# A change to a kernel

A Trainium2 kernel in raw Bass. Each change is traced through the code before it is run; then its result is given, and at the end why.

## The inputs

From the reference program:

~~~python
D_MODEL = 1024
BATCH = 1
SEQ = 512
DEPTH = 1
CHUNK = 64
MIX_WIDTH = D_MODEL
CONV_W = MIX_WIDTH // 2
LRU_W = MIX_WIDTH - CONV_W
N_CONV_HEADS = 8
N_LRU_HEADS = 8
CONV_HD = CONV_W // N_CONV_HEADS
LRU_HD = LRU_W // N_LRU_HEADS
SHORT_CONV_K = 3
LRU_CONV_K = 4
LRU_C = 8.0
N_IN = 3 * CONV_W + 2 * LRU_W
PEER_HEADS = 8
PEER_TOPK = 16
N_KEYS = 128
N_EXPERTS = N_KEYS * N_KEYS
PEER_DK = 128
PEER_DK_HALF = PEER_DK // 2
PEER_BLOCK = 128
EPS = 1e-6
Q_BLOCK = 128
A_HEADS = 8
A_HEAD_DIM = 64
A_WIDTH = A_HEADS * A_HEAD_DIM
B_HEADS = 8
B_Q_RANK = 256
B_KV_RANK = 128
B_NOPE = 64
B_ROPE = 32
B_V_DIM = 64
B_WIDTH = B_HEADS * B_V_DIM
ROPE_BASE = 10000.0
FFN_HIDDEN = 2816
NORM_EPS = 1e-6
NEG_INF = -1e30
IN_SIZES = (A_WIDTH, A_WIDTH, A_WIDTH, A_HEADS, B_Q_RANK, B_KV_RANK, B_ROPE, D_MODEL, D_MODEL)
IN_WIDTH = 3 * A_WIDTH + A_HEADS + B_Q_RANK + B_KV_RANK + B_ROPE + 2 * D_MODEL
_drawn_inputs = setup_inputs
def setup_inputs(seed=0):
    out = dict(first_inputs(seed))
    for name, value in second_inputs(seed + 1).items():
        if name != "x":
            out[name + "_2"] = value
    return out
def setup_inputs(seed=0):
    import zlib
    import numpy as np
    out = dict(_drawn_inputs(seed))
    spreads = {}
    factors = {'norm1_g': 4.772,
     'conv_b_b': 2.77,
     'b_r': 8.0,
     'b_i': 8.0,
     'gn_a': 8.0,
     'gn_b': 8.0,
     'norm2_g': 6.252,
     'norm_mix_g_2': 3.368,
     'q_a_norm_g_2': 8.0,
     'kv_a_norm_g_2': 8.0,
     'b_gate_2': 8.0,
     'norm_ffn_g_2': 6.956}
    for name, (base, spread) in spreads.items():
        noise = np.random.default_rng([zlib.crc32(name.encode()), seed]).standard_normal(out[name].shape)
        drawn = base * np.exp(spread * noise) if base else spread * noise
        out[name] = __import__('jax').numpy.asarray(drawn.astype(out[name].dtype))
    for name, factor in factors.items():
        out[name] = (out[name] * factor).astype(out[name].dtype)
    return out
~~~

## The kernel

This version passes the check below. Parts that the changes do not touch are left out, as marked.

~~~python
import math
from contextlib import ExitStack
import numpy as np
import concourse.bass as bass
from concourse import mybir
F32 = mybir.dt.float32
F32R = mybir.dt.float32r
I32 = mybir.dt.int32
U32 = mybir.dt.uint32
ALU = mybir.AluOpType
ACT = mybir.ActivationFunctionType
AX_X = mybir.AxisListType.X
P = 128
T = 512
D = 1024
KD = D // P
TB = T // P
# ... lines 18 to 20 left out
HEADS = 8
# ... lines 22 to 24 left out
N_KEYS = 128
# ... lines 26 to 68 left out
def two_pi_parts(scale, bits, n):
    rest, parts = 2 * math.pi * scale, []
# ... lines 71 to 79 left out
    def inc(self, key):
        self.count += self.step
        if self.counting:
            assert key not in self.values, key
            self.values[key] = self.count
        assert self.values[key] == self.count, key
        return self.sem, self.step
# ... lines 87 to 139 left out
def build(nc, a, out_cols, values, counting):
    with ExitStack() as ctx:
        def sb(name, shape, dt=F32, scope=ctx):
            return scope.enter_context(nc.sbuf_tensor(name, shape, dt))
# ... lines 144 to 162 left out
        zeros_stored = [signal(f"zeros{tb}_stored", 16) for tb in range(SCATTERED)]
# ... lines 164 to 169 left out
        x_put_aside = [signal(f"x{k}_put_aside", 16) for k in range(KD)]
        x_returned = [signal(f"x{k}_returned", 16) for k in range(KD)]
        gate_stored = [signal(f"gate{i}_stored", 16) for i in range(4)]
# ... lines 173 to 177 left out
        q_rot_landed = [signal(f"q_rot{i}_landed", 16) for i in range(2)]
        k_twice = [signal(f"k_twice{i}_landed", 16) for i in range(2)]
        out_stored = signal("out_stored", 16)
        banks = Banks([ctx.enter_context(nc.psum_tensor(f"bank{i}", [P, T], F32)) for i in range(N_BANKS)])
        stat_bank = ctx.enter_context(nc.psum_tensor("bank_stat", [P, T], F32))
        columns = sb("columns", [P, N_COLUMNS])
        consts = sb("consts", [P, N_CONSTS])
        scope = ExitStack()
# ... lines 186 to 191 stand in the diff
        scope = ExitStack()
        latent_kv_hi = sb("latent_kv_hi", [P, T], F32R, scope)
        latent_kv_lo = sb("latent_kv_lo", [P, T], F32R, scope)
        scope.close()
        v_b_lo = sb("v_b_lo", [P, TB, 512], F32R)
        ada = sb("ada", [P, 48])
        gain2 = sb("gain2", [P, KD])
        ada_sum = sb("ada_sum", [P, 48])
# ... lines 200 to 204 left out
        zeros = sb("zeros", [P, P])
        gain_mix = sb("gain_mix", [P, KD])
        gate_bias = sb("gate_bias", [P, 16])
        table = sb("rotation_table", [P, T])
# ... lines 209 to 211 left out
        scope = ExitStack()
# ... lines 213 to 238 left out
        scope.close()
        scope = ExitStack()
        hidden = [sb(f"hidden{i}", [P, GROUP, T], F32, scope) for i in range(2)]
        route = ExitStack()
# ... lines 243 to 265 left out
        keys = stage[1][:].rearrange("p g j t -> p (g j t)")[:, 0:HEADS * N_KEYS].rearrange("p (h n) -> p h n", h=HEADS)
        route.close()
# ... lines 268 to 273 left out
        scope.close()
# ... lines 275 to 280 left out
        att = ExitStack()
        h_scale = sb("h_scale", [P, T], F32, att)
        ident_r = sb("ident_r", [P, P], F32R, att)
        causal_r = sb("causal_r", [P, P], F32R, att)
        pick_r = sb("pick_r", [P, HEADS], F32R, att)
        bias_r = sb("key_bias", [P, T], F32R, att)
        stats = sb("att_stats", [P, 64, 3], F32, att)
        k_rot = sb("k_rot", [P, T], F32R, att)
        cosine = sb("cosine", [P, T], F32, att)
        scope = ExitStack()
        v_a_hi = sb("v_a_hi", [P, TB, 512], F32R, scope)
# ... lines 292 to 307 stand in the diff
        small = sb("small", [P, T], F32, early)
        qk = sb("qk", [P, 2, T], F32, early)
        k_turned = sb("k_turned", [P, 2, T], F32, early)
        forget_rows = sb("forget", [P, 5, T], F32, early)
        early.close()
        prob_hi = [sb(f"prob_hi{i}", [P, 13, P], F32R, scope) for i in range(2)]
        prob_lo = [sb(f"prob_lo{i}", [P, 13, P], F32R, scope) for i in range(2)]
        early = ExitStack()
        k_mask = sb("k_mask", [TB, T], F32, early)
        early.close()
        early = ExitStack()
        rot_hi = sb("rot_hi", [P, 2, T], F32R, early)
# ... lines 320 to 330 stand in the diff
        att.close()
        forget = forget_rows[0:HEADS]
        latent_hi = [latent_q_hi[:, 0, :], latent_q_hi[:, 1, :], latent_kv_hi[:]]
# ... lines 334 to 342 stand in the diff
        scope = ExitStack()
        f_hi = sb("ffn_hi", [P, FFN_TILES, T], F32R, scope)
        f_lo = sb("ffn_lo", [P, FFN_TILES, T], F32R, scope)
        silu = sb("silu", [P, 2, T], F32, scope)
        ffn_scale = sb("ffn_scale", [P, T], F32, scope)
        scope.close()
        def const(name):
# ... lines 350 to 366 left out
        ADA_AT = {column: j for j, column in enumerate(ADA_ORDER) if column is not None}
        ADA_BEFORE = {j: max([i for i in range(j) if ADA_ORDER[i] is not None], default=None) for j in range(48)}
# ... lines 369 to 376 left out
        def beside_u(g):
            return KEPT <= g < N_GROUPS - 1
        STEPS = HEADS * TB // 2 + 3
        GATE_AT = [{2 * n: [(n, 0)] for n in range(8)}, {}]
        for n in range(8):
            GATE_AT[0][2 * n + 1] = [(n, 1)]
        for n in range(9, 16):
# ... lines 384 to 392 stand in the diff
            return slice(64 * (h % 2), 64 * (h % 2) + 64)
        def lo_rows(h):
            return hi_rows(h + 1)
        UNITS = [(kind, h, i) for kind in (0, 1) for h in range(HEADS) for i in range(TB)]
        block_over = {}
        ROUTED_AT = [[None] * HEADS + list(range(ROUTE_STEPS - HEADS))]
        for tb in range(1, TB):
# ... lines 400 to 415 left out
        def tensor():
            M = nc.tensor
            def take(key):
                bank = banks.take(key)
                before = banks.before(key)
                for done in (act, dve):
                    if before in done:
                        M.wait_ge(*done[before])
                return bank
            def partial(key, bank, n, m_hi, m_lo, tiles, start, stop, ready=None):
                hi, lo = w_hi[n % SPLIT], w_lo[n % SPLIT]
                M.wait_ge(*hi_done[n])
                for i, (c, k) in enumerate(tiles):
                    if ready:
                        for done in ready(k):
                            M.wait_ge(*done)
# ... lines 432 to 456 left out
            def spread(key, at, expanded_values=None):
                bank = take(key)
                for tb in range(TB):
                    r = rms[:, at + tb:at + tb + 1].broadcast_to([P, P]) if expanded_values is None \
# ... lines 461 to 500 left out
            for k in range(KD):
                for done in ready(k):
                    M.wait_ge(*done)
# ... lines 504 to 564 left out
            for h in range(HEADS + 1):
                if h < HEADS:
                    product(("q", h), BLOCK_AT["w_q", h], h_hi_tiles, h_lo_tiles, h_ready("h2") if h == 0 else None)
                if h:
                    M.wait_ge(*act["q", h - 1])
                    if h == 1:
                        M.wait_ge(*keys_landed["keys"])
                    for c in range(2):
                        bank = take(("score", h - 1, c))
                        for tb in range(TB):
                            ins = M.matmul(bank[:, tb * N_KEYS:(tb + 1) * N_KEYS],
                                           q_tile[64 * c:64 * c + 64, (h - 1) % 2, tb * P:(tb + 1) * P],
                                           keys[64 * c:64 * c + 64, h - 1, :], start=True, stop=True)
# ... lines 578 to 611 left out
            product(("latent", 0), BLOCK_AT["w_latent2", 0], h_hi_tiles, h_lo_tiles)
# ... lines 613 to 619 left out
            product(("latent", 1), BLOCK_AT["w_latent2", 1], h_hi_tiles, h_lo_tiles)
            M.wait_ge(*dve["x2_both"])
            spread("h_scale", 8)
            product(("latent", 2), BLOCK_AT["w_latent2", 2], h_hi_tiles, h_lo_tiles)
# ... lines 624 to 630 left out
            def queries(n):
                names = [("q_nope", p) for p in range(4)] if n == 0 else [("q_rope", 0), ("q_swap", 0), ("q_rope", 1), ("q_swap", 1)]
                b = BLOCK_AT["w_q_up", n]
                M.wait_ge(*hi_done[b])
                M.wait_ge(*lo_done(b))
                for key in names:
                    take(key)
                    at = key[1] if n == 0 else key[1] + (2 if key[0] == "q_swap" else 0)
                    for k in range(2):
                        ins = latent_product(key, b, k * 512 + at * P, k, k, k == 0, k == 1)
                    ins.then_inc(*pe.inc(key))
                block_over[b] = names[-1]
            for n in range(8):
                if n == 6:
                    M.wait_ge(*act["latent_hi", 1])
                    M.wait_ge(*dve["latent_lo", 1])
                    queries(1)
# ... lines 648 to 658 left out
            for n in range(4):
# ... lines 660 to 662 left out
                for kk in range(2):
                    k = 2 * n + kk
                    for tb, bank in enumerate(taken):
                        w = slice(kk * 512, kk * 512 + 512)
                        t = slice(tb * P, tb * P + P)
# ... lines 668 to 671 left out
            def keys_and_values(part):
                b = BLOCK_AT["w_kv_up", 0]
                M.wait_ge(*hi_done[b])
                M.wait_ge(*lo_done(b))
                if part == 0:
                    for p in range(HEADS // 2):
                        take(("kb", p))
                        latent_product(("kb", p), b, p * P, 0, 2, True, True).then_inc(*pe.inc(("kb", p)))
                else:
                    for tb in range(TB):
                        bank = take(("vb", tb))
                        t = slice(tb * P, tb * P + P)
                        three(bank[:], latent_kv_hi[:, t], latent_kv_lo[:, t], w_hi[b % SPLIT][:, 512:], w_lo[b % SPLIT][:, 512:],
                              True, True).then_inc(*pe.inc(("vb", tb)))
                    block_over[b] = ("vb", TB - 1)
            def gate_part(n, half):
# ... lines 688 to 695 left out
                for k in range(6) if half == 0 else range(6, KD):
                    M.matmul(stat_bank[:], hi[:, k * P:(k + 1) * P], h_lo[:, k, :], start=k == 0, stop=False)
                    M.matmul(stat_bank[:], hi[:, k * P:(k + 1) * P], h_hi[:, k, :], start=False, stop=False)
                if half == 1:
                    M.wait_ge(*lo_done(b))
                    for k in range(KD):
                        ins = M.matmul(stat_bank[:], lo[:, k * P:(k + 1) * P], h_hi[:, k, :], start=False, stop=k == KD - 1)
                    ins.then_inc(*pe.inc(("gates", n)))
# ... lines 704 to 710 stand in the diff
                    M.wait_ge(*act["constants"])
                    M.wait_ge(*dve["qk_lo", 7])
                    M.wait_ge(*dve["bias_lo"])
                if u == HEADS * TB:
                    M.wait_ge(*dve["k_rot_lo"])
                if kind == 1 and i == 0:
                    M.wait_ge(*dve["kb", p])
                    M.wait_ge(*dve["q_nope", p])
                    M.wait_ge(*q_rot_landed[h // 4][h // 4])
# ... lines 720 to 728 stand in the diff
                        ins = M.matmul(bank[:, n - P:n], ident_r[:], causal_r[:], start=False, stop=True)
                    else:
                        ins = M.matmul(bank[:, 0:n], q_rot(h)[0:MASKED, q], k_rot[0:MASKED, 0:n], start=False, stop=True)
                    ins.then_inc(*pe.inc(("att", u + e)))
            def turn(u):
                kind, h, i = UNITS[u]
                bank = take(("att_turn", u))
                M.wait_ge(*pool["att_prob", u])
# ... lines 737 to 739 left out
            def att_values(head_no):
# ... lines 741 to 746 left out
                pair = slice((h // 2) * P, (h // 2) * P + P)
                for kb in range(TB):
                    blocks = slice(4 * kb, 3 * kb + TB)
# ... lines 750 to 763 left out
            for kind in range(2):
                for step in range(STEPS):
# ... lines 766 to 768 left out
                    if kind == 0 and step == STEPS - 3:
                        keys_and_values(0)
# ... lines 771 to 773 left out
                    if kind == 1 and step == STEPS - 3:
                        spread("final", 0)
                    if kind == 1 and STEPS - 3 <= step < STEPS - 1:
                        branch("branch_a", step - (STEPS - 3), 0)
                    if step < STEPS - 3:
                        score(s)
                    if 2 <= step < STEPS - 1:
# ... lines 781 to 791 stand in the diff
                branch("branch_b", k, 8)
            for k in range(KD):
                product(("out2", k), BLOCK_AT["w_out2", k], tiles_of(merged_hi), tiles_of(merged_lo),
                        (lambda n: [act["merged_hi", n], dve["merged_lo", n]]) if k == 0 else None)
            for f in range(FFN_TILES):
                product(("ffn_gate", f), BLOCK_AT["w_ffn_gate", f], h_hi_tiles, h_lo_tiles, h_ready("h4") if f == 0 else None)
                if f == 0:
# ... lines 799 to 821 left out
        def scalar():
# ... lines 823 to 835 left out
            def root(key, at, n, width):
                S.activation(rms[:, at:at + n], stat_bank[:, at:at + n], ACT.Sqrt, bias=col("eps"),
                             scale=1.0 / width).then_inc(*act.inc(key))
# ... lines 839 to 892 left out
            for c in range(4):
                S.activation(u_fac[:, c, :], r_gate[:, c, :], ACT.Tanh, scale=decay[:, c:c + 1]).then_inc(*act.inc(("tanh", c)))
                S.wait_ge(*act["tanh", c])
                S.activation(r_gate[:, c, :], r_gate[:, c, :], ACT.Exp, scale=minus_decay[:, c:c + 1]) \
# ... lines 897 to 919 left out
            def head_expand(tiles):
                for c in tiles:
# ... lines 922 to 930 left out
                    S.activation(expanded[c % 2][:].rearrange("p (n d) -> p n d", d=HEAD_DIM),
                                 rms[:, at:at + 8].unsqueeze(2).broadcast_to([P, 8, HEAD_DIM]), ACT.Copy) \
# ... lines 933 to 1046 left out
            for i, g in enumerate(MIX_ORDER):
# ... lines 1048 to 1051 left out
                for k in range(KD):
# ... lines 1053 to 1055 left out
                    if i == len(MIX_ORDER) - 2 and k == KD - 1:
                        S.wait_ge(*dve["angle"])
                        S.activation(table[:], table[:], ACT.Sin).then_inc(*act.inc("sine"))
                    if i == len(MIX_ORDER) - 1:
# ... lines 1060 to 1062 left out
                        S.activation(h_hi[:, k, :], x[:, k, :], ACT.Copy, scale=gain_mix[:, k:k + 1]) \
                            .then_inc(*act.inc(("h3_hi", k)))
                        for s in range(2):
# ... lines 1066 to 1068 left out
                            S.activation(scaled[:, s, :] if first else square[:, s, :], x[:, k, :], ACT.Square,
                                         scale=col("final", k) if s else 1.0).then_inc(*act.inc(("x2_square", s, k)))
# ... lines 1071 to 1077 left out
            S.activation(r_new, r_new, ACT.Sqrt, bias=col("eps"), scale=1.0 / D).then_inc(*act.inc("x2_new"))
# ... lines 1079 to 1082 left out
            for t in range(2):
                S.wait_ge(*dve["latent", t])
                S.activation(square[:, t, :], latent[:, t, :], ACT.Square).then_inc(*act.inc(("latent_square", t)))
            def hi_of_latent(n):
                S.wait_ge(*dve["latent_scaled", n])
                if n == 2:
                    for k in range(4, KD):
                        S.wait_ge(*x_put_aside[k][k])
                S.activation(latent_hi[n], temporary(n % 2), ACT.Identity, bias=0.0).then_inc(*act.inc(("latent_hi", n)))
            def copy(key, dst, src, wait, scale=1.0):
                S.wait_ge(*wait)
                S.activation(dst, src, ACT.Copy, scale=scale).then_inc(*act.inc(key))
            for n in range(8):
                split_hi(BLOCK_AT["w_qk2", n] + 3)
                if n == 0:
                    S.wait_ge(*pe["q_sum"])
                    root("q_root", 12, TB, 2 * P)
                    S.wait_ge(*dve["latent", 2])
                    S.activation(square[:, 0, :], latent[:, 2, :], ACT.Square).then_inc(*act.inc(("latent_square", 2)))
# ... lines 1102 to 1108 left out
                for e in range(2):
                    h = 2 * (n % 4) + e
                    copy(("qk_hi", n) if e else ("qk_hi_even", n), (query if n < 4 else key_hi)[hi_rows(h), h, :],
                         qk[hi_rows(h), n % 2, :], dve["qk", n], ATT_SCALE_A if n < 4 else 1.0)
                if n >= 6:
                    copy(("rot_hi", n - 6), rot_hi[:, n - 6, :], turned_queries[n - 6][:, 0, :], dve["turned", n - 6], ATT_SCALE_B)
# ... lines 1115 to 1125 left out
                split_hi(BLOCK_AT["w_v2", n] + 3)
            copy("bias_hi", bias_r[0:HEADS, :], forget[:, 4, :], dve["key_bias"])
            for tb in range(TB):
                copy(("va", tb), v_a_hi[:, tb, :], banks["va", tb][:],
                     pe["va_block", 3], r_both[:, tb:tb + 1])
            split_hi(BLOCK_AT["w_gates2", 1] + 1)
            def keys_hi(pairs):
                for p in pairs:
# ... lines 1134 to 1141 stand in the diff
                for p in range(4):
                    for h in (2 * p, 2 * p + 1):
                        copy(("q_nope", p) if h % 2 else ("q_nope_even", p), query[hi_rows(h), h, :], banks["q_nope", p][hi_rows(h), :],
                             pe["q_nope", p], ATT_SCALE_B)
            def gate_2(n):
                S.wait_ge(*dve["gates", n])
                S.activation(gate_tile(n), gate_tile(n), ACT.Tanh, bias=gate_bias[:, n:n + 1], scale=0.5).then_inc(*act.inc(("gate_2", n)))
            def exponent(u):
# ... lines 1150 to 1154 left out
                S.activation(prob[u % 4][:, 0:n], banks["att", u][:, 0:n], ACT.Exp, bias=stats[:, u, 0:1],
                             accum_out=stats[:, u, 1:2]).then_inc(*act.inc(("att", u)))
# ... lines 1157 to 1162 left out
            def att_copy(head_no):
                kind, h = divmod(head_no, HEADS)
                r, tile = hi_rows(h), 4 * kind + h // 2
                if head_no == 0:
                    S.wait_ge(*rot_stored["masks"])
                if head_no < 14:
                    copy(("att_values", head_no), att_whole[tile][r, :], banks["att_values", head_no][r, :], pe["att_values", head_no])
                else:
                    copy(("att_hi", head_no), att_hi[r, tile, :], banks["att_values", head_no][r, :], pe["att_values", head_no])
            def att_tiles_hi(tiles):
                for tile in tiles:
                    copy(("att_hi_tile", tile), att_hi[:, tile, :], att_whole[tile], pe["gates", 15])
            for kind in range(2):
                for step in range(STEPS):
# ... lines 1177 to 1195 left out
                            split_hi(BLOCK_AT["w_gates2", n + 1] + 1)
                        elif n == 7:
                            split_hi(BLOCK_AT["w_kv_up", 0] + 1)
                        elif n == 15:
                            split_hi(BLOCK_AT["w_branch_a", 0] + 1)
                        else:
                            split_hi(BLOCK_AT["w_gates2", n + 1] + 1)
                    if kind == 0 and step == STEPS - 3:
# ... lines 1204 to 1210 stand in the diff
                    if kind == 1 and step == STEPS - 3:
                        S.wait_ge(*dve["gates", 15])
                        copy("final", final_rstd[:], banks["final"][:], pe["final"])
# ... lines 1214 to 1220 stand in the diff
                split_hi(BLOCK_AT["w_branch_b", m2] + 3)
                for n in range(2):
                    k = 2 * m2 + n
                    S.wait_ge(*dve["merged", k])
                    S.activation(merged_hi[:, k, :], merged[:, k, :], ACT.Copy, scale=0.5).then_inc(*act.inc(("merged_hi", k)))
            for k in range(KD):
                split_hi(BLOCK_AT["w_out2", k] + 3)
                S.wait_ge(*dve["x3", k])
                S.activation(h_hi[:, k, :], x[:, k, :], ACT.Copy, scale=col("norm_ffn", k)).then_inc(*act.inc(("h4_hi", k)))
# ... lines 1230 to 1252 left out
        def vector():
# ... lines 1254 to 1279 left out
            def ada_tile(j):
                V.wait_ge(*ada_landed[ada_slot(j)][j])
                if ADA_BEFORE[j] is not None:
                    V.wait_ge(*dve["ada", ADA_BEFORE[j]])
                V.tensor_tensor_reduce(out=ada_scratch[:], in0=ada_raw[ada_slot(j)], in1=c_act[:], scale=1.0, scalar=0.0,
# ... lines 1285 to 1294 left out
            def low(key, dst, tmp, hi, shift=None):
                if shift is None:
# ... lines 1297 to 1444 left out
            def add_to_x(k, product, key, gate=None, done=None):
                V.wait_ge(*pe[done or product])
                if gate is None:
# ... lines 1448 to 1476 left out
            def lockstep(*chains):
# ... lines 1478 to 1485 left out
                for done in before:
                    V.wait_ge(*done)
            def top16(src, value, at, removed):
                return [lambda: V.max(value[:, 0:8], src),
                        lambda: V.max_index(at[:, 0:8], value[:, 0:8], src),
                        lambda: V.match_replace(src, value[:, 0:8], src, removed),
                        lambda: V.max(value[:, 8:16], src),
                        lambda: V.max_index(at[:, 8:16], value[:, 8:16], src)]
            def sums_of(dst, h):
                return lambda: V.tensor_tensor(dst, top_s[:, h, 0, :].unsqueeze(2).broadcast_to([P, TOPK, TOPK]),
                                               top_s[:, h, 1, :].unsqueeze(1).broadcast_to([P, TOPK, TOPK]), ALU.add)
            top_f = top_s
            def route_tokens(tb):
# ... lines 1499 to 1513 left out
                for c in range(2):
                    for q in range(2):
                        hs = slice(4 * q, 4 * q + 4)
                        chain(V.tensor_tensor(sums16[:].rearrange("p h a b -> p (h a) b"),
                                              half_f[:, c, hs, :].rearrange("p h s -> p (h s)").unsqueeze(2)
                                              .broadcast_to([P, 4 * TOPK, TOPK]),
                                              const("iota16").unsqueeze(1).broadcast_to([P, 4 * TOPK, TOPK]), ALU.is_equal))
                        chain(V.tensor_tensor(sums16[:], sums16[:], top_f[:, hs, c, :].unsqueeze(2)
                                              .broadcast_to([P, 4, TOPK, TOPK]), ALU.mult))
# ... lines 1523 to 1526 left out
                V.tensor_tensor(w, best[:], best[:, :, 0:1].broadcast_to([P, HEADS, TOPK]), ALU.subtract) \
# ... lines 1528 to 1544 left out
                chain(V.tensor_tensor(w_out, w, total[:, 1, :].unsqueeze(2).broadcast_to([P, HEADS, TOPK]), ALU.mult), ("routed", tb))
                yield
            def make_hot(tb, quad):
# ... lines 1548 to 1556 left out
                V.tensor_tensor(hot[:], placed[:, 0, t0:t0 + 4].unsqueeze(2).broadcast_to([P, 4, P]),
                                const("iota").unsqueeze(1).broadcast_to([P, 4, P]), ALU.is_equal) \
# ... lines 1559 to 1608 left out
            def table_steps():
                V.wait_ge(*position_landed["position"])
                yield chain(V.tensor_copy(table[:], position[:]))
                yield chain(V.tensor_scalar(table[:], table[:], col("inv_freq"), None, ALU.mult))
                rounder = 1.5 * 2.0 ** 23
                for scale, parts in ((256.0, two_pi_parts(256.0, 10, 5)), (1.0, two_pi_parts(1.0, 14, 2))):
                    yield chain(V.tensor_scalar(turns[:], table[:], 1.0 / (2 * math.pi * scale), rounder, ALU.mult, ALU.add))
                    yield chain(V.tensor_scalar(turns[:], turns[:], -rounder, None, ALU.add))
                    for part in parts:
                        yield chain(V.scalar_tensor_tensor(table[:], turns[:], -part, table[:], ALU.mult, ALU.add))
                yield chain(V.tensor_scalar(table[:], table[:], col("phase"), None, ALU.add))
                yield chain(V.tensor_scalar(turns[:], table[:], math.pi, -2 * math.pi, ALU.is_gt, ALU.mult))
                yield chain(V.tensor_tensor(table[:], table[:], turns[:], ALU.add))
                yield chain(V.tensor_scalar(table[:], table[:], 3.1415925, -3.1415925, ALU.min, ALU.max), "angle")
# ... lines 1623 to 1640 left out
            chain(V.tensor_scalar(table[:], table[:], col("sign"), None, ALU.mult), "table")
# ... lines 1642 to 1664 left out
            for t in range(3):
                scaled_product(latent[:, t, :], ("latent", t))
                dve.also(("latent", t), ("latent", t))
# ... lines 1668 to 1671 left out
            V.tensor_tensor(k_turned[64:96, 0, :], small[64:96, :], table[64:96, :], ALU.mult).then_inc(*dve.inc("k_cosine"))
            V.tensor_tensor(k_turned[64:96, 1, :], small[96:128, :], table[96:128, :], ALU.mult).then_inc(*dve.inc("k_sine"))
# ... lines 1674 to 1679 left out
            def latent_scaled(t, spread):
                if t == 2:
                    V.wait_ge(*dve["latent_lo", 0])
                V.scalar_tensor_tensor(temporary(t % 2), latent[:, t, :], col("q_norm", t) if t < 2 else col("kv_norm"),
                                       banks[spread][:], ALU.mult, ALU.mult).then_inc(*dve.inc(("latent_scaled", t)))
            def latent_lo_part(t):
                V.wait_ge(*act["latent_hi", t])
                low(("latent_lo", t), latent_lo[t], temporary(t % 2), latent_hi[t])
            def low_of_scaled(key, dst, src, scale, hi, wait):
                V.wait_ge(*wait)
                V.scalar_tensor_tensor(dst, src, scale, hi.bitcast(F32), ALU.mult, ALU.subtract).then_inc(*dve.inc(key))
# ... lines 1691 to 1700 stand in the diff
            for n in range(8):
                split_lo(BLOCK_AT["w_qk2", n] + 2)
# ... lines 1703 to 1708 stand in the diff
                        V.wait_ge(*pe["q_swap", j])
                        V.tensor_tensor(turned[:, 1, :], banks["q_swap", j][:], table[:], ALU.mult).then_inc(*dve.inc(("q_swap", j)))
                        V.wait_ge(*dve["q_swap", j])
                        V.tensor_tensor(turned[:, 0, :], turned[:, 0, :], turned[:, 1, :], ALU.add).then_inc(*dve.inc(("turned", j)))
                if n >= 2:
                    V.wait_ge(*dve["qk_lo", n - 2])
                scaled_product(qk[:, n % 2, :], ("qk", n))
                if n:
# ... lines 1717 to 1737 left out
            rot_low(1)
            V.wait_ge(*act["k_rot_hi"])
            low("k_rot_lo", k_rot[64:96, :], k_turned[0:32, 0, :], k_rot[0:32, :])
            for n in range(4):
                split_lo(BLOCK_AT["w_v2", n] + 2)
                for _ in range(4):
                    next(forgetting, None)
            for _ in forgetting:
# ... lines 1746 to 1753 stand in the diff
            split_lo(BLOCK_AT["w_gates2", 0] + 1)
            def keys_lo(pairs):
                for p in pairs:
                    lows_of_heads(("kb", p), p, banks["kb", p], 1.0, act["kb", p], True)
            def values_lo():
                V.wait_ge(*pe["vb", TB - 1])
                for tb in range(TB):
                    V.wait_ge(*act["vb", tb])
                    low(("vb", tb), v_b_lo[:, tb, :], banks["vb", tb][:], v_b_hi[:, tb, :])
            def queries_lo():
# ... lines 1764 to 1772 stand in the diff
                n = (UNITS[u][2] + 1) * P
                V.wait_ge(*pe["att", u])
                V.tensor_reduce(stats[:, u, 0:1], banks["att", u][:, 0:n], AX_X, ALU.max, negate=True) \
                    .then_inc(*dve.inc(("att_max", u)))
            def reciprocal(u):
                V.wait_ge(*act["att", u])
                V.reciprocal(stats[:, u, 2:3], stats[:, u, 1:2]).then_inc(*dve.inc(("att_sum", u)))
# ... lines 1780 to 1785 left out
            def att_low(head_no):
                r, tile = hi_rows(head_no), 4 + head_no % HEADS // 2
# ... lines 1788 to 1790 left out
            def att_tiles_lo(tiles):
                for tile in tiles:
                    V.wait_ge(*act["att_hi_tile", tile])
                    low(("att_lo_tile", tile), att_lo[:, tile, :], att_whole[tile], att_hi[:, tile, :])
# ... lines 1795 to 1799 left out
            for kind in range(2):
                for step in range(STEPS):
# ... lines 1802 to 1810 left out
                    if kind == 0 and step == STEPS - 3:
                        keys_lo((0, 1))
# ... lines 1813 to 1815 left out
                    if kind == 0 and step == STEPS - 3:
                        keys_lo((2, 3))
# ... lines 1818 to 1821 left out
                    for n, half in GATE_AT[kind].get(step, ()):
                        if half == 0:
                            split_lo((BLOCK_AT["w_kv_up", 0] if n == 7 else BLOCK_AT["w_branch_a", 0] if n == 15 else
                                      BLOCK_AT["w_gates2", n + 1]) + 1)
                        elif n == 7:
                            split_lo(BLOCK_AT["w_gates2", 8] + 1)
                    if kind == 0 and step == STEPS - 3:
# ... lines 1829 to 1842 stand in the diff
                    k = 2 * m2 + n
                    if k:
                        branch_a_out(k)
            def merged_low(k):
                V.wait_ge(*act["merged_hi", k])
                V.scalar_tensor_tensor(merged_lo[:, k, :], merged[:, k, :], 0.5, merged_hi[:, k, :].bitcast(F32),
                                       ALU.mult, ALU.subtract).then_inc(*dve.inc(("merged_lo", k)))
# ... lines 1850 to 1887 left out
            for m in range(KD):
                split_lo(BLOCK_AT["w_ffn_down", m, 2] + 2)
                add_to_x(m, ("down", m), ("x4", m), done=("down", m, 2))
# ... lines 1891 to 1895 left out
        def gpsimd():
            G = nc.gpsimd
            split = [0]
            def split_lo(limit):
                while split[0] < min(limit, len(PLAN)):
                    n = split[0]
                    if n in POOL_LOW:
                        w = block_width(n)
                        G.wait_ge(*hi_done[n])
                        G.tensor_tensor(w_lo[n % SPLIT][:, 0:w], w_raw[n % RAW][:, 0:w], w_hi[n % SPLIT][:, 0:w].bitcast(F32),
                                        ALU.subtract).then_inc(*lo_pool.inc(n))
                    split[0] += 1
            def x_adds(name, k, ready):
                if k == 1:
                    G.wait_ge(*act[name + "_square", 0])
                if 1 < k < KD - 1:
                    G.wait_ge(*pool[name + "_added", k - 1])
                if 0 < k < KD - 1:
                    G.wait_ge(*ready)
                    G.tensor_tensor(scaled[:, 0, :], scaled[:, 0, :], square[:, k % 2, :], ALU.add) \
                        .then_inc(*pool.inc((name + "_added", k)))
            G.memset(zeros[:], 0.0).then_inc(*pool.inc("zeros"))
            split_lo(1)
            G.memset(padded[:, :, 0:3], 0.0).then_inc(*pool.inc("pad"))
            for i in range(8):
                split_lo(i + 2)
            G.memset(conv_pad[:, :, 0:2], 0.0).then_inc(*pool.inc("conv_pad"))
            for i in range(8, 18):
                split_lo(i + 2)
            def head_lo(c):
                G.wait_ge(*act["y_hi", c])
                G.tensor_tensor(y_lo[c], temporary(c), y_hi[c].bitcast(F32), ALU.subtract).then_inc(*pool.inc(("y_lo", c)))
# ... lines 1928 to 1940 left out
            for tb in range(SCATTERED):
                G.wait_ge(*zeros_stored[tb][N_GROUPS - 1])
                G.wait_ge(*dve["routed", tb])
                for h in range(HEADS):
                    if h:
                        G.wait_ge(*scattered[tb, h - 1, TOPK - 1])
                    for n in range(TOPK):
                        c = h * TOPK + n
                        G.indirect_dma_start(out=coef_store[:], out_offset=bass.IndirectOffsetOnAxis(ap=place_at[:, tb, c:c + 1], axis=0),
                                             in_=share[:, tb, c:c + 1], in_offset=None, compute_op=ALU.add) \
                            .then_inc(*scattered.inc((tb, h, n)))
            G.wait_ge(*scattered[SCATTERED - 1, HEADS - 1, TOPK - 1])
            G.wait_ge(*stage_stored[0][T // TOK - 2])
            G.wait_ge(*stage_stored[1][T // TOK - 1])
            def load_group(i):
                if i < len(MIX_ORDER):
                    g = MIX_ORDER[i]
                    if i >= 2:
                        G.wait_ge(*dve["mix_lo", MIX_ORDER[i - 2], GROUP - 1])
                    G.dma_start(weight[g % 2][:].rearrange("p s j t -> p (s j t)"),
                                coefs[g].rearrange("p s j t -> p (s j t)")).then_inc(*weight_landed[g % 2].inc(g))
                    if g < KEPT:
                        G.wait_ge(*hidden_stored[g % 2][g, HALF])
                        G.dma_start(hidden[g % 2][:], hidden_store[g]).then_inc(*hidden_landed[g % 2].inc(g))
            load_group(0)
            load_group(1)
            G.dma_start(position[:], a["positions"]).then_inc(*position_landed.inc("position"))
            for i in range(2, len(MIX_ORDER)):
                load_group(i)
            last = MIX_ORDER[-1]
            for k in range(KD - 1):
                for s in range(2):
                    if k:
                        G.wait_ge(*act["x2_square", s, k])
                        if k > 1:
                            G.wait_ge(*pool["x2_added", s, k - 1])
# ... lines 1977 to 1982 stand in the diff
                G.wait_ge(*dve["att_sum", u])
                G.tensor_scalar(p, p, stats[:, u, 2:3], None, ALU.mult).then_inc(*pool.inc(("att_prob", u)))
            for m2 in range(4):
                split_lo(BLOCK_AT["w_branch_a", m2] + 2)
            for m2 in range(4):
                split_lo(BLOCK_AT["w_branch_b", m2] + 2)
            for k in range(KD):
                x_adds("x3", k, act["x3_square", k])
            for f in range(FFN_TILES):
                G.wait_ge(*act["silu", f])
                if f == 0:
                    G.wait_ge(*act["ffn_scale"])
                G.tensor_tensor(silu[:, f % 2, :], silu[:, f % 2, :], ffn_scale[:], ALU.mult).then_inc(*pool.inc(("silu", f)))
            for m in range(KD):
                x_adds("x4", m, act["x4_square", m])
        def sync():
# ... lines 1999 to 2015 left out
            def store_zeros():
                if zeroed[0] < SCATTERED * N_GROUPS:
                    tb, g = divmod(zeroed[0], N_GROUPS)
                    Y.dma_start(coefs[g, :, 8 * tb:8 * tb + 8].rearrange("p s j t -> p s (j t)"),
                                zeros[:].unsqueeze(1).broadcast_to([P, P // TOK, P])).then_inc(*zeros_stored[tb].inc(g))
# ... lines 2021 to 2042 left out
            for i in range(8, 20):
                load_weights(i + 5)
                if i == 8:
                    Y.wait_ge(*pool["zeros"])
# ... lines 2047 to 2057 left out
            Y.dma_start(keys, a["keys"]).then_inc(*keys_landed.inc("keys"))
# ... lines 2059 to 2086 left out
            for k in range(KD):
                load_weights(BLOCK_AT["expert_v", last * KD + k] + 5)
                Y.wait_ge(*dve["x2", last, k])
                Y.dma_start(x_store[:, k, :], x[:, k, :]).then_inc(*x_put_aside[k].inc(k))
# ... lines 2091 to 2093 left out
            Y.wait_ge(*dve["table"])
            for n in range(4):
                Y.dma_start(cosine[32 * n:32 * n + 32, :], table[64:96, :]).then_inc(*cosine_landed.inc(n))
# ... lines 2097 to 2099 left out
            Y.dma_start(table[64:96, :], table[96:128, :]).then_inc(*sine_landed.inc("sine"))
            def keys_twice(kind):
                for part in range(2):
                    Y.dma_start(key_hi[lo_rows(part), part::2, :].bitcast(F32), key_hi[hi_rows(part), part::2, :].bitcast(F32)) \
                        .then_inc(*k_twice[part].inc(kind))
            def store_gate(n):
                Y.wait_ge(*act["gate_2", n])
                Y.dma_start(gate_store[:, n, :], gate_tile(n)).then_inc(*gate_stored[n % 4].inc(n))
# ... lines 2108 to 2111 left out
            for n in range(4):
                r = slice(32 * n, 32 * n + 32)
# ... lines 2114 to 2116 left out
            Y.dma_start(rot_store[96:MASKED, :, :], a["mask_rows"][:, 0, :].unsqueeze(1).broadcast_to([TB, HEADS, T])) \
# ... lines 2118 to 2131 left out
            Y.wait_ge(*pe["att", 2 * HEADS * TB - 1])
            for n in range(12, 16):
                Y.wait_ge(*gate_stored[n % 4][n])
# ... lines 2135 to 2155 left out
def constant_matrices():
    r = np.arange(P)
    m = {
# ... lines 2159 to 2161 left out
        "iota": np.broadcast_to(r[None, :], (P, P)),
        "causal": np.where(r[None, :] <= r[:, None], 0.0, NEG),
        "pick": (r[:, None] % 32 == np.arange(HEADS)[None, :]) & (r[:, None] < 64),
        "iota16": np.broadcast_to(np.arange(16)[None, :], (P, 16)),
    }
    return np.concatenate([m[n].astype(np.float32) for n, _ in CONSTS], axis=1)
def lay_out(i):
# ... lines 2169 to 2174 left out
    forget_col = np.zeros((P, 1), f32)
# ... lines 2176 to 2193 left out
    out["c_rows"] = np.broadcast_to(i["c"][0], (P, D))
# ... lines 2195 to 2199 left out
    gates = np.zeros((P, 2, 4, P), f32)
    for g, name in enumerate(("w_r", "w_i")):
        for h in range(HEADS):
            r = slice(64 * (h % 2), 64 * (h % 2) + 64)
            gates[r, g, h // 2, r] = i[name][0, h]
    out["w_lru_gates"] = gates
    out["keys"] = i["sub_keys"][0].transpose(1, 3, 0, 2).reshape(P, HEADS, N_KEYS)
# ... lines 2207 to 2211 left out
    small = np.concatenate([fa, np.zeros((D, 56), f32), kr, kr[:, half:], kr[:, :half]], axis=1)
# ... lines 2213 to 2232 left out
    out["positions"] = np.broadcast_to(i["positions_2"][0], (P, T))
# ... lines 2234 to 2248 left out
~~~

## The check

Each version is built for the chip and then run in the instruction-level simulator with its race detector on. The run must end, and the outputs must be finite and agree with the reference within bounds. A version can fail by a data race, a semaphore race, a deadlock, NaN or inf, wrong values, a read of memory that it has not written, or a refusal by the build. The simulator fills memory that was never written with NaN and refuses most reads of bytes that still belong to an earlier tile.

## Change 1, to the kernel above

~~~diff
--- before.py
+++ after.py
@@ -186,6 +186,9 @@
         x = sb("residual", [P, KD, T], F32, scope)
         scope.close()
         scope = ExitStack()
+        turned_tiles = sb("turned_queries", [P, 4, T], F32, scope)
+        scope.close()
+        scope = ExitStack()
         v_a_lo = sb("v_a_lo", [P, TB, 512], F32R, scope)
         scope.close()
         q_rot_b = sb("q_rot_b", [P, 4, T], F32R)
@@ -292,16 +295,17 @@
         scope.close()
         q_rot_a = sb("q_rot_a", [P, 4, T], F32R, att)
         scope = ExitStack()
-        gate_tiles = sb("gate_tiles", [P, 4, T], F32, scope)
+        latent_q_hi = sb("latent_q_hi", [P, 2, T], F32R, scope)
+        latent_q_lo = sb("latent_q_lo", [P, 2, T], F32R, scope)
         scope.close()
         v_b_hi = sb("v_b_hi", [P, TB, 512], F32R, att)
         scope = ExitStack()
         query = sb("queries", [P, HEADS, T], F32R, scope)
         key_hi = sb("keys_hi", [P, HEADS, T], F32R, scope)
-        key_lo = sb("keys_lo", [P, 4, T], F32R, scope)
+        key_lo = sb("keys_lo", [P, HEADS, T], F32R, scope)
         scope.close()
         gates = sb("gates", [P, 16, T], F32, att)
-        sb("keys_rest", [P, 4, T], F32, att)
+        keys_rest = sb("keys_rest", [P, HEADS, T], F32, att)
         scope = ExitStack()
         early = ExitStack()
         latent = sb("latent", [P, 3, T], F32, early)
@@ -320,11 +324,6 @@
         rot_lo = sb("rot_lo", [P, 2, T], F32R, early)
         early.close()
         att_a = sb("att_a", [P, 4, T], F32, scope)
-        early = ExitStack()
-        latent_q_hi = sb("latent_q_hi", [P, 2, T], F32R, early)
-        latent_q_lo = sb("latent_q_lo", [P, 2, T], F32R, early)
-        early.close()
-        att_b = sb("att_b", [P, 3, T], F32, scope)
         scope.close()
         merged_hi = sb("merged_hi", [P, KD, T], F32R, att)
         merged_lo = sb("merged_lo", [P, KD, T], F32R, att)
@@ -334,9 +333,9 @@
         latent_lo = [latent_q_lo[:, 0, :], latent_q_lo[:, 1, :], latent_kv_lo[:]]
         r_x, r_new, r_both = rms[:, 0:4], rms[:, 4:8], rms[:, 8:12]
         prob = [square[:, 0, :], square[:, 1, :], scaled[:, 0, :], scaled[:, 1, :]]
-        turned_queries = [gate_tiles[:, 0:2, :], gate_tiles[:, 2:4, :]]
+        turned_queries = [turned_tiles[:, 0:2, :], turned_tiles[:, 2:4, :]]
         att_hi, att_lo = h_hi, h_lo
-        att_whole = [att_a[:, j, :] for j in range(4)] + [att_b[:, j, :] for j in range(3)]
+        att_whole = [att_a[:, j, :] for j in range(4)] + [keys_rest[:, 2 * j, :] for j in range(3)]
         final_rstd = h_scale
         v_hi, v_lo = (v_a_hi, v_b_hi), (v_a_lo, v_b_lo)
         merged = gates
@@ -384,9 +383,7 @@
             GATE_AT[1][2 * n - 17] = [(n, 0)]
             GATE_AT[1][2 * n - 16] = [(n, 1)]
         def gate_tile(n):
-            return gate_tiles[:, n % 4, :] if n < 8 else (table, cosine)[n % 2][:]
-        def gate_tile_free(n):
-            return n - 4 if 4 <= n < 8 else n - 2 if n >= 10 else None
+            return (table, cosine)[n % 2][:]
         def q_rot(h):
             return (q_rot_a, q_rot_b)[h // 4][:, h % 4, :]
         def hi_rows(h):
@@ -704,7 +701,6 @@
                     block_over[b] = ("gates", n)
             def score(u):
                 kind, h, i = UNITS[u]
-                r = slice(64 * (h % 2), 64 * (h % 2) + 64)
                 p = h // 2
                 units = [(take(("att", u + e)), (i + e + 1) * P, slice((i + e) * P, (i + e) * P + P)) for e in range(2)]
                 if u == 0:
@@ -720,9 +716,8 @@
                 if u % (HEADS * TB) == 0:
                     for part in range(2):
                         M.wait_ge(*k_twice[part][kind])
-                for bank, n, q in units:
-                    M.matmul(bank[:, 0:n], query[r, h, q], key_lo[r, p, 0:n], start=True, stop=False)
                 for e, (bank, n, q) in enumerate(units):
+                    M.matmul(bank[:, 0:n], query[:, h, q], key_lo[:, h, 0:n], start=True, stop=False)
                     M.matmul(bank[:, 0:n], query[:, h, q], key_hi[:, h, 0:n], start=False, stop=False)
                     if kind == 0:
                         M.matmul(bank[:, 0:n], pick_r[:, h:h + 1].broadcast_to([P, P]), bias_r[:, 0:n], start=False, stop=False)
@@ -781,11 +776,11 @@
                         turn(s - 4)
                         turn(s - 3)
                     if kind == 0 and step == STEPS - 2:
-                        keys_and_values(1)
+                        queries(0)
                     if step % 2 == 0 and step >= 4:
                         att_values(kind * HEADS + step // 2 - 2)
                 if kind == 0:
-                    queries(0)
+                    keys_and_values(1)
             for k in range(2, KD):
                 branch("branch_a", k, 0)
             for k in range(KD):
@@ -1134,8 +1129,7 @@
                     for h in (2 * p, 2 * p + 1):
                         copy(("kb", p) if h % 2 else ("kb_even", p), key_hi[hi_rows(h), h, :], banks["kb", p][hi_rows(h), :], pe["kb", p])
             def values_hi():
-                for n in range(4, 8):
-                    S.wait_ge(*gate_stored[n % 4][n])
+                S.wait_ge(*pe["q_nope", 3])
                 for tb in range(TB):
                     copy(("vb", tb), v_b_hi[:, tb, :], banks["vb", tb][:], pe["vb", tb])
             def queries_hi():
@@ -1204,7 +1198,7 @@
                         split_hi(BLOCK_AT["w_q_up", 0] + 1)
                     if kind == 0 and step == STEPS - 2:
                         gate_2(8)
-                        values_hi()
+                        queries_hi()
                     if kind == 1 and step == STEPS - 4:
                         att_tiles_hi(range(4))
                         split_hi(BLOCK_AT["w_branch_a", 1] + 1)
@@ -1214,7 +1208,7 @@
                         att_tiles_hi(range(4, 7))
                 if kind == 0:
                     split_hi(BLOCK_AT["w_gates2", 9] + 1)
-                    queries_hi()
+                    values_hi()
             for m2 in range(4):
                 split_hi(BLOCK_AT["w_branch_a", m2] + 3)
             for m2 in range(4):
@@ -1691,10 +1685,12 @@
             def lows_of_heads(key, p, src, scale, wait, keys):
                 V.wait_ge(*wait)
                 for h in (2 * p, 2 * p + 1):
-                    V.scalar_tensor_tensor(key_lo[hi_rows(h), p, :] if keys else query[lo_rows(h), h, :], src[hi_rows(h), :], scale,
+                    V.scalar_tensor_tensor(key_lo[hi_rows(h), h, :] if keys else query[lo_rows(h), h, :], src[hi_rows(h), :], scale,
                                            (key_hi if keys else query)[hi_rows(h), h, :].bitcast(F32), ALU.mult, ALU.subtract) \
                         .then_inc(*dve.inc(key if h % 2 else ("even",) + key))
             def qk_lo(n):
+                if n == 4:
+                    V.wait_ge(*pool["keys_zero"])
                 lows_of_heads(("qk_lo", n), n % 4, qk[:, n % 2, :], ATT_SCALE_A if n < 4 else 1.0, act["qk_hi", n], n >= 4)
             def rot_low(j):
                 low_of_scaled(("rot_lo", j), rot_lo[:, j, :], turned_queries[j][:, 0, :], ATT_SCALE_B, rot_hi[:, j, :], act["rot_hi", j])
@@ -1703,6 +1699,8 @@
                 if n == 6:
                     V.wait_ge(*cosine_landed[3])
                     V.wait_ge(*sine_landed["sine"])
+                    for k in range(4):
+                        V.wait_ge(*x_put_aside[k][k])
                     for j, turned in enumerate(turned_queries):
                         V.wait_ge(*pe["q_rope", j])
                         V.tensor_tensor(turned[:, 0, :], banks["q_rope", j][:], cosine[:], ALU.mult).then_inc(*dve.inc(("q_rope", j)))
@@ -1746,8 +1744,6 @@
                 pass
             V.wait_ge(*act["bias_hi"])
             low("bias_lo", bias_r[32:32 + HEADS, :], forget[:, 4, :], bias_r[0:HEADS, :])
-            for k in range(4):
-                V.wait_ge(*x_put_aside[k][k])
             for tb in range(TB):
                 low_of_scaled(("va", tb), v_lo[0][:, tb, :], banks["va", tb][:], r_both[:, tb:tb + 1],
                               v_a_hi[:, tb, :], act["va", tb])
@@ -1764,9 +1760,8 @@
                 for p in range(4):
                     lows_of_heads(("q_nope", p), p, banks["q_nope", p], ATT_SCALE_B, act["q_nope", p], False)
             def gate_scaled(n):
-                if gate_tile_free(n) is not None:
-                    done = gate_tile_free(n)
-                    V.wait_ge(*gate_stored[done % 4][done])
+                if n >= 2:
+                    V.wait_ge(*gate_stored[(n - 2) % 4][n - 2])
                 V.wait_ge(*pe["gates", n])
                 V.tensor_tensor(gate_tile(n), stat_bank[:], h_scale[:], ALU.mult).then_inc(*dve.inc(("gates", n)))
             def row_max(u):
@@ -1829,14 +1824,14 @@
                         split_lo(BLOCK_AT["w_q_up", 0] + 1)
                     if kind == 0 and step == STEPS - 2:
                         gate_scaled(8)
-                        values_lo()
+                        queries_lo()
                     if kind == 1 and step == STEPS - 4:
                         att_tiles_lo(range(4))
                     if kind == 1 and step == STEPS - 3:
                         att_tiles_lo(range(4, 7))
                 if kind == 0:
                     split_lo(BLOCK_AT["w_gates2", 9] + 1)
-                    queries_lo()
+                    values_lo()
             for m2 in range(4):
                 split_lo(BLOCK_AT["w_branch_a", m2] + 2)
                 for n in range(2):
@@ -1977,6 +1972,9 @@
                         G.tensor_tensor(scaled[:, s, :], scaled[:, s, :], square[:, s, :], ALU.add) \
                             .then_inc(*pool.inc(("x2_added", s, k)))
             split_lo(BLOCK_AT["w_small2", 0] + 2)
+            G.wait_ge(*pe["latent", 0])
+            G.tensor_copy(key_lo[:].rearrange("p h (a n) -> p (h a) n", n=P), zeros[:].unsqueeze(1).broadcast_to([P, HEADS * TB, P])) \
+                .then_inc(*pool.inc("keys_zero"))
             split_lo(BLOCK_AT["w_gates2", 0])
             for u, (kind, h, i) in enumerate(UNITS):
                 p = prob[u % 4][:, 0:(i + 1) * P]
~~~

### Trace

1. Hunks in order.
- a. Adds `turned_tiles` [P,4,T] F32 in a closed scope after `x`, before `v_a_lo`.
- b. Moves `latent_q_hi/lo` to the place of `gate_tiles`. `key_lo` grows from 4 slots to 8; `keys_rest` grows from 4 to 8 and gets a Python variable.
- c. Removes the old `latent_q` allocation and `att_b`.
- d. `turned_queries` points at `turned_tiles`; `att_whole[4..6]` becomes `keys_rest[:, 0/2/4, :]`.
- e. `gate_tile(n)` is always `table` or `cosine`; `gate_tile_free` goes.
- f. `score`: the `key_lo` matmul uses 128 rows, `key_lo[:, h, 0:n]`, inside the per-unit loop.
- g. PE swaps `queries(0)` and `keys_and_values(1)`.
- h. `values_hi` waits on `pe["q_nope", 3]` instead of `gate_stored` 4 to 7; ACT swaps `queries_hi` and `values_hi`.
- i. `lows_of_heads` writes `key_lo[hi_rows(h), h]`; `qk_lo(4)` waits on `pool["keys_zero"]`.
- j. The `x_put_aside` 0 to 3 waits on DVE move up to `n == 6`.
- k. `gate_scaled` waits on `gate_stored[n-2]`; DVE swaps `queries_lo` and `values_lo`.
- l. GpSimd zeroes `key_lo` after `pe["latent", 0]`.

2. Layout. One [P,1,T] fp32 row is 2 KiB per partition. After a closed scope the next allocation starts at the same base. `x` is 16 KiB at base B. `turned_tiles` takes B to B+8, which is `x[:, 0:4]`. `v_a_lo` and `q_rot_b` are also 8 KiB at B, so no space is added. `latent_q_hi/lo` (4+4 KiB) replace `gate_tiles` (8 KiB) under `v_b_hi` (8 KiB). At base A, `query` is 0 to 16, `key_hi` 16 to 32, `key_lo` 32 to 48. `gates` is 0 to 32, `keys_rest` 32 to 48, exactly over `key_lo`. Everything after it up to `att.close()` moves up 8 KiB. The following scope holds `latent`, `small`, `qk`, `k_turned`, `forget`: 6+2+4+4+10 = 26 KiB. Its later use was probabilities 4×6.5 = 26, `att_a` 8, `latent_q` 8: 42 KiB; now 34. `merged_hi/lo` is 32. The top was 40+42 = 82 KiB above A and is now 48+34 = 82. The peak is unchanged.

3. Is `turned_tiles` ordered against `x`? DVE waits on `x_put_aside[k][k]`, k = 0 to 3, at `n == 6`, before the first `turned[:, 0, :]` write; those are the DMAs that read `x[:, 0:4]`. Later DVE writes `v_a_lo` over the same bytes, after `rot_low(1)`, which waits on `act["rot_hi", 1]`, so the ACT reads are over. `q_rot_b` also starts at B; its landing DMA stands in omitted lines. The wait removed before the `va` lows is covered by the earlier one on the same queue.

4. `latent_q` under `v_b_hi`. `queries(0)` reads `latent_q` on PE, now at step `STEPS - 2` = 17 (`STEPS` = 16+3 = 19). `values_hi` writes `v_b_hi` only after `pe["q_nope", 3]`, the last product of `queries(0)`. The Trainium skill, "TensorE: Matmul & The Clock Gate", states that matmuls complete in program order, so all reads are finished. The dropped `gate_stored` 4 to 7 waits guarded `gate_tiles`, which no longer exists.

5. The swap on three engines. PE step 16 runs `keys_and_values(0)` on block `w_kv_up`, step 17 runs `queries(0)` on `w_q_up` 0, and `keys_and_values(1)` follows the loop. ACT and DVE split `w_q_up` 0 at step 16. The splits of `w_gates2` 9 come after step 17 and before `values_hi`/`values_lo`. `block_over[w_kv_up]` is still `("vb", 3)`, now reached later. Could a split wait on it in a cycle? PE's `keys_and_values(1)` waits on splits already issued and on `take`, whose earlier bank users (`att_turn`, `q_nope`) are drained at step 17, before those splits. `SPLIT` and `split_hi` are left out; the step-16 split of `w_q_up` 0 cannot be checked against `("vb", 3)`. `queries_hi` overwrites `query` after `pe["q_nope", p]`, issued after the last kind-0 score at step 15. No printed cycle.

6. The zeroing of `key_lo`. The output is [128, 32, 128] and the input `zeros` broadcast to the same shape, SBUF only, legal for GpSimd. The previous instruction that wrote `zeros` is long past. Whether `pe["latent", 0]` covers the earlier tenant of those bytes depends on omitted layouts. `qk_lo(4)`, the first write of key lows, waits on `keys_zero`. Score 0 waits on `dve["qk_lo", 7]`, later on the DVE queue than that wait, so every byte is written before the first read.

7. Score arithmetic. `query[:, h]` holds hi in `hi_rows(h)` and lo in `lo_rows(h)`. `key_lo[:, h]` holds lo in `hi_rows(h)` and zero in `lo_rows(h)`. The product is q_hi·k_lo as before, provided the zero half stays zero. Each unit has its own bank and `start=True` first.

8. Does `att_whole` spoil the zero half? Tile 4+j is `keys_rest[:, 2j]`, the bytes of `key_lo[:, 2j]`. `att_copy(8)` writes rows 0:64 of slot 0 and `att_copy(9)` rows 64:128 of slot 0; heads 10, 11 use slot 2; heads 12, 13 slot 4. Kind-1 head h is scored at steps 2h and 2h+1; `att_values(8+h)` runs at step 2h+4. Slot 0 is read at steps 0 and 1, written after step 4. Slot 4 is read at steps 8 and 9, written after step 12. Each copy waits on `pe["att_values", head_no]`, later than those scores. No slot is overwritten while needed, and `keys_lo` wrote kind-1 lows earlier, ordered through `dve["kb", p]`.

9. Gates in `table` and `cosine` from n = 0. Gate 0 is written at kind-0 step 1 or so, after `pe["gates", 0]`. The DVE readers of both (`k_cosine`, `k_sine`, `q_rope`, `q_swap`) finished far earlier, and `rot_low` and score waits chain them. The DMAs on `table` and `cosine` are covered by `cosine_landed[3]` and `sine_landed`. For n = 2, `gate_stored[0][0]` guards `table`; n = 3 waits on slot 1 for `cosine`; n = 15 on `gate_stored[1][13]`. ACT's in-place `gate_2(n)` waits on `dve["gates", n]`.

10. Semaphores `gate_stored[n % 4]`. Store n and store n+4 share one. Store n+4 follows `gate_2(n+4)`, after `gate_scaled(n+4)`, after DVE waited for store n at `gate_scaled(n+2)`. The Trainium skill, "DMA: Bandwidth & Descriptors", warns about two DMAs in flight on one semaphore; here only one is. The tighter wait needs the sync queue to issue store n−2 before anything depending on gate n. That queue's order around `store_gate` is left out; the same distance of two already holds for n ≥ 10.

11. Weighing. Space is unchanged, aliases are closed by printed waits, and the arithmetic holds. The riskiest new access is the GpSimd write over `key_lo`, closed forward by `V.wait_ge(*pool["keys_zero"])` and backward by `G.wait_ge(*pe["latent", 0])`. The longer life of the `w_kv_up` weight slot and the sync order rest on omitted lines. No printed line gives a fault, so a pass is expected.

Verdict before the run: it passes the check (chance of passing: 62 in 100).

### Result

The version passed the check. It also gave the right result on a Trainium2 chip.

## Why change 1 passed

A near version read memory that it had not written, or went out of bounds:

~~~text
RuntimeError: Attempt to read data for sbuf tensor keys_lo (id: 105) accessed memory that's potentially conflicting with
  - keys_rest (line 143, 
~~~

From that version to this one:

~~~diff
--- before.py
+++ after.py
@@ -1974,5 +1974,6 @@
             split_lo(BLOCK_AT["w_small2", 0] + 2)
             G.wait_ge(*pe["latent", 0])
-            G.memset(keys_rest[:], 0.0).then_inc(*pool.inc("keys_zero"))
+            G.tensor_copy(key_lo[:].rearrange("p h (a n) -> p (h a) n", n=P), zeros[:].unsqueeze(1).broadcast_to([P, HEADS * TB, P])) \
+                .then_inc(*pool.inc("keys_zero"))
             split_lo(BLOCK_AT["w_gates2", 0])
             for u, (kind, h, i) in enumerate(UNITS):
~~~

The weak place is the widened matmul in `score`: `key_lo[:, h, 0:n]` now reads all 128 partitions, while `lows_of_heads` writes only `key_lo[hi_rows(h), h, :]`, 64 per head. The other 64 must be zero, since they meet the low part of `query`. In the kernel before the change the read was `key_lo[r, p, 0:n]`, only rows that DVE had written.

`G.tensor_copy(key_lo[:].rearrange(...), zeros[:]...)` writes all 8 slots under the name that `score` reads. `V.wait_ge(*pool["keys_zero"])` in `qk_lo(4)` puts it before the key lows, and `M.wait_ge(*dve["qk_lo", 7])` before score 0.

The near version used `G.memset(keys_rest[:], 0.0)`: the same 16 KiB per partition, the same waits, another tensor. The `lo_rows(h)` halves were then last written as `keys_rest`, and the message names that pair: a read of `keys_lo` conflicting with `keys_rest`. The reader is likely the first `key_lo` matmul of score 0; the message does not name it.

The rule comes from the message and the check: for most reads in the simulator, bytes must be last written under the tensor that reads them. The memset would likely leave the same zeros on a chip; not run.

The passing version still writes `keys_rest`, in `att_copy`, but only slots 0, 2 and 4, each after `pe["att_values", head_no]`, which follows the last score that reads that slot.

The trace in hindsight. Step 6 decided it, with steps 7 and 8, but it argued from waits and bytes and did not say that the zeroing must be written under the name `key_lo`, which is what separates this version from the near one.

Resting on left-out lines or a guess: step 3 (the `q_rot_b` landing DMA), step 5 (`SPLIT`, the earlier bank users), step 6 (the earlier tenant behind `pe["latent", 0]`, and "long past" for `zeros`, closed with no wait quoted), step 9 ("step 1 or so") and step 10 (sync order around `store_gate`). Step 11 overstates when it calls the aliases closed by printed waits, since steps 3 and 6 leave two of them to omitted lines. The pass settles these for the checked run: no deadlock over the `w_kv_up` slot or `gate_stored`, no race reported, and the space fits.

To carry over. When a matmul operand is widened to rows that must be zero and its tensor shares bytes with another tensor, check that the zeroing is written under the name the matmul reads. Check too that each write through the other name comes either before that zeroing or after the last read of that slot.
